# A change to a kernel

A Trainium2 kernel in raw Bass. Each change is traced through the code before it is run; then its result is given, and at the end why.

## The inputs

From the reference program:

~~~python
D_MODEL = 1024
BATCH = 1
SEQ = 512
DEPTH = 2
GRID_W = 64
N_MIXERS = 2
NA_HEADS = 16
NA_HEAD_DIM = D_MODEL // NA_HEADS
NA_KH = 8
NA_KW = 16
DA_HEADS = 8
DA_HEAD_DIM = D_MODEL // (2 * DA_HEADS)
Q_BLOCK = 128
T5_BUCKETS = 32
T5_MAX_DIST = 128
D_FF = 2816
CONV_WIDTH = 3
PLE_DIM = 256
N_NORMS = 5
N_A_LAYERS = (DEPTH + 1) // 2
N_B_LAYERS = DEPTH // 2
EPS = 1e-6
DEPTH_2 = 1
CHUNK = 64
HEAD_DIM = 64
N_MIX_HEADS = D_MODEL // HEAD_DIM
MLA_HEADS = N_MIX_HEADS // 4
RWKV_HEADS = (N_MIX_HEADS - MLA_HEADS) // 2
GDN_HEADS = N_MIX_HEADS - MLA_HEADS - RWKV_HEADS
RWKV_WIDTH = RWKV_HEADS * HEAD_DIM
MLA_WIDTH = MLA_HEADS * HEAD_DIM
GDN_WIDTH = GDN_HEADS * HEAD_DIM
MIX_WIDTH = RWKV_WIDTH + MLA_WIDTH + GDN_WIDTH
RWKV_DECAY_LORA = 64
RWKV_ICLR_LORA = 64
RWKV_GATE_LORA = 128
RWKV_GN_EPS = 64e-5
MLA_NOPE_DIM = 64
MLA_ROPE_DIM = 32
MLA_QK_DIM = MLA_NOPE_DIM + MLA_ROPE_DIM
MLA_V_DIM = HEAD_DIM
MLA_Q_LORA = 256
MLA_KV_LORA = 128
ROPE_BASE = 10000.0
def setup_inputs(seed=0):
    out = dict(first_inputs(seed))
    for name, value in second_inputs(seed + 1).items():
        if name != "x":
            out[name + "_2"] = value
    return out
def setup_inputs(seed=0):
    import zlib
    import numpy as np
    out = dict(_drawn_inputs(seed))
    spreads = {}
    factors = {'t5_table': 3.665,
     'ffn_conv_b': 3.503,
     'rwkv_w2_2': 8.0,
     'rwkv_a0_2': 8.0,
     'rwkv_k_k_2': 2.976,
     'rwkv_k_a_2': 2.774,
     'rwkv_gn_g_2': 8.0,
     'rwkv_gn_b_2': 53.357,
     'mla_q_norm_g_2': 8.0,
     'mla_w_uq_2': 2.777,
     'mla_kv_norm_g_2': 8.0,
     'mla_q_qk_g_2': 8.0,
     'mla_k_qk_g_2': 8.0,
     'gdn_o_norm_g_2': 7.171,
     'ln_ffn_g_2': 4.636,
     'rwkv_r_k_2': 2.807}
    for name, (base, spread) in spreads.items():
        noise = np.random.default_rng([zlib.crc32(name.encode()), seed]).standard_normal(out[name].shape)
        drawn = base * np.exp(spread * noise) if base else spread * noise
        out[name] = jnp.asarray(drawn.astype(out[name].dtype))
    for name, factor in factors.items():
        out[name] = (out[name] * factor).astype(out[name].dtype)
    return out
~~~

## The kernel

This version passes the check below. Parts that the changes do not touch are left out, as marked.

~~~python
import math
from collections import namedtuple
from contextlib import ExitStack
import numpy as np
import concourse.bass as bass
from concourse import mybir
F32 = mybir.dt.float32
F32R = mybir.dt.float32r
I32 = mybir.dt.int32
ALU = mybir.AluOpType
ACT = mybir.ActivationFunctionType
AX = mybir.AxisListType
LN_EXP = "natural_log_exp_and_others"
P = 128
S = 512
TT = S // P
# ... lines 17 to 33 left out
CHUNK = 64
NCH = S // CHUNK
MIX_T = 3
MLA_HEADS, MLA_QK, MLA_NOPE, MLA_ROPE = 4, 96, 64, 32
# ... lines 38 to 50 left out
    at = 0
# ... lines 52 to 62 left out
def _consts():
    at = 0
    for name, n in (("ident", P), ("ones", P), ("heads", P),
                    ("strict_low", CHUNK), ("incl_up", CHUNK), ("up0", 2 * CHUNK), ("up1", 2 * CHUNK), ("levels", 6 * CHUNK), ("mla_mask", P),
                    ("restart", S), ("row_sel", 6 * CHUNK), ("pair_sel", 3 * P), ("ident2", CHUNK)):
# ... lines 68 to 71 left out
def constants():
    c = np.zeros((P, N_CONSTS), np.float32)
    def put(name, a):
        at, n = CONSTS[name]
        c[:a.shape[0], at:at + a.shape[1]] = a
    i = np.arange(P)
    same = (i[:, None] // CHUNK) == (i[None, :] // CHUNK)
# ... lines 79 to 85 left out
    for lv in range(6):
        w = 1 << lv
# ... lines 88 to 98 left out
    pair = np.zeros((P, 3, P), np.float32)
    for t in range(3):
        pair[64 + 2 * t + i // CHUNK, t, i] = 1.0
    put("pair_sel", pair.reshape(P, -1))
    put("ident2", (i[:, None] % CHUNK == np.arange(CHUNK)[None]).astype(np.float32))
# ... lines 104 to 107 left out
def mla_constants():
    c = np.zeros((P, N_MLA_CONSTS), np.float32)
    def put(name, a):
        at, n = MLA_CONSTS[name]
# ... lines 112 to 118 left out
    half = MLA_ROPE // 2
    rot = np.zeros((MLA_ROPE, MLA_ROPE), np.float32)
    for r in range(half):
        rot[half + r, r] = -1.0
        rot[r, half + r] = 1.0
# ... lines 124 to 127 left out
    put("freq", np.tile(f, P // half)[:, None])
# ... lines 129 to 148 left out
    def c(self, name, rows=slice(0, P)):
        at, n = CONSTS[name]
        return self.const[rows, at:at + n]
    def p(self, name, j=0, rows=slice(0, P)):
        return self.par[rows, PARAMS[name] + j:PARAMS[name] + j + 1]
    def refill(self, sp, n, after=0):
# ... lines 155 to 167 left out
class Stage:
# ... lines 169 to 186 left out
    def ps(self, name, shape):
        return self.ctx.enter_context(self.k.nc.psum_tensor(f"{self.name}_{name}", shape, F32))
class Splitter:
# ... lines 190 to 195 left out
        self.more = []
# ... lines 197 to 208 left out
    def split_chunk(self, dve, turn, c):
        k, g = self.k, self.g0 + c
        dve.wait_ge(self.w_rounded, turn * RING + (c + 1))
        dve.tensor_tensor(self.w_lo[:, c % self.slots, :], k.ring[:, g % RING, :], self.w_hi[:, c % self.slots, :].bitcast(F32),
                          ALU.subtract).then_inc(k.chunk_split, 1)
    def round_rhs(self, act, src, slot):
        act.activation(self.hi(slot), src, ACT.Copy).then_inc(self.rhs_rounded, 1)
    def split_rhs(self, dve, src, slot, ready):
        dve.wait_ge(self.rhs_rounded, ready)
        dve.tensor_tensor(self.lo(slot), src, self.hi(slot).bitcast(F32),
                          ALU.subtract).then_inc(self.rhs_split, 1)
# ... lines 220 to 243 left out
class Front:
    def __init__(self, k, st, splitter, rhs=None, pre=None, ms=None):
        self.k, self.s, self.rhs, self.pre = k, splitter, rhs, pre
        if pre:
            self.ms = ms if ms is not None else st.ps("ms", [P, 2, S])
# ... lines 249 to 271 left out
    def vector(self, dve):
        k, s = self.k, self.s
        s.split_chunk(dve, 0, 0)
        for j in range(DT):
            if self.pre:
                dve.wait_ge(s.rhs_rounded, j + 1)
                dve.scalar_tensor_tensor(out=s.r_lo[:, j, :], in0=k.X[:, j, :], scalar=k.p(self.pre, j),
                                         in1=s.r_hi[:, j, :].bitcast(F32), op0=ALU.mult,
                                         op1=ALU.subtract).then_inc(s.rhs_split, 1)
# ... lines 281 to 340 left out
def down_steps(eng, n, rhs, split, more=0, between=None):
# ... lines 342 to 359 left out
def project(k, name, n_tiles, rhs, evacuation, pre=None):
    with Stage(k, name) as st:
        sp_ = Splitter(k, st, DT)
        front = Front(k, st, sp_, rhs, pre)
        acc = st.ps("acc", [P, 4, S])
# ... lines 365 to 416 left out
def up_down(k, name, n_up, n_down, evacuation, mid, pre):
    with Stage(k, name) as st:
        sp_ = Splitter(k, st, DT, DT + 2)
        banks = st.ps("banks", [P, 8, S])
# ... lines 421 to 573 left out
def neighborhood(k, st, sp_, banks, sb, rhs, out):
# ... lines 575 to 598 left out
    def half(h):
        return slice(64 * h, 64 * h + 64)
# ... lines 601 to 623 left out
    def tensor(pe, wo):
# ... lines 625 to 642 left out
        def scores(t, part):
# ... lines 644 to 647 left out
            for b in range(2):
                for h in range(2):
                    mm = pe.matmul(s_ps[:, h, b, :], qb[half(h), t % 2, (2 * part + b) * P:(2 * part + b + 1) * P],
                                   window(kb[half(h), t % 2, :], 2 * part + b), start=True, stop=True)
# ... lines 652 to 665 left out
        def weigh(t):
            pe.wait_ge(t_free, turn_of(t, 3))
            pe.wait_ge(out_split, t) if t else pe.wait_ge(rstd_done, 1)
            for b in range(NB):
                for part in range(2):
                    for h in range(2):
                        mm = pe.matmul(o_ps[half(h), b, :], vt[:, 2 * b + part, half(h)], et[:, h, 2 * b + part, :],
# ... lines 673 to 728 left out
    def vector(dve):
# ... lines 730 to 774 left out
        def heads_lo(t):
            dve.wait_ge(o_out, t + 1)
            dve.tensor_tensor(by_block(sp_.lo(out[t])), o_ps.rearrange("p b (r c) -> p b r c", c=QC),
                              by_block(sp_.hi(out[t])).bitcast(F32), ALU.subtract).then_inc(out_split, 1)
        split(0)
        for j in range(DT):
            dve.wait_ge(sp_.rhs_rounded, j + 1)
            dve.scalar_tensor_tensor(out=sp_.lo(rhs[j]), in0=k.X[:, j, :], scalar=k.p("g00", j), in1=sp_.hi(rhs[j]).bitcast(F32),
                                     op0=ALU.mult, op1=ALU.subtract).then_inc(sp_.rhs_split, 1)
# ... lines 784 to 889 left out
def differential(k, st, sp_, banks, sb, rhs, out, at, rhs_at):
# ... lines 891 to 935 left out
    def half(m):
        return slice(64 * m, 64 * m + 64)
# ... lines 938 to 959 left out
    def tensor(pe, wo):
# ... lines 961 to 983 left out
        def score(n):
# ... lines 985 to 991 left out
            for part, (q, key) in enumerate(((qh, kh), (qh, kl), (ql, kh))):
                for m in range(2):
                    mm = pe.matmul(s_ps[:, m, :], q[half(m), h % 2, i * P:i * P + P], key[half(m), h % 2, :], start=part == 0, stop=part == 2)
# ... lines 995 to 1059 left out
    def vector(dve):
# ... lines 1061 to 1076 left out
        def split_qk(c):
            kind, h = ORDER[c]
            if kind < 2:
                dve.wait_ge(qk_rounded, ROUNDED.index(c) + 1)
                dve.tensor_tensor(lo[kind][:, h % 2, :], (qb, kb)[kind][:, h % 2, :], hi[:, 2 * kind + h % 2, :].bitcast(F32), ALU.subtract).then_inc(qk_split, 1)
# ... lines 1082 to 1110 left out
        def heads_lo(h):
            dve.wait_ge(out_rounded, h + 1)
            dve.tensor_tensor(sp_.lo(out[h]), heads[:, h % 2, :], sp_.hi(out[h]).bitcast(F32), ALU.subtract).then_inc(out_split, 1)
# ... lines 1114 to 1117 left out
        for n in range(NBLK + 1):
            if n == 0:
# ... lines 1120 to 1124 left out
                link(dve.tensor_tensor(nlam[:, 1:2], lexp[:, 1:2], lexp[:, 0:1], ALU.subtract))
# ... lines 1126 to 1232 left out
    def lo_x(dve, j):
        dve.wait_ge(sp_.rhs_rounded, rhs_at + j + 1)
        dve.scalar_tensor_tensor(out=sp_.lo(rhs[j]), in0=k.X[:, j, :], scalar=k.p("g10", j), in1=sp_.hi(rhs[j]).bitcast(F32),
                                 op0=ALU.mult, op1=ALU.subtract).then_inc(sp_.rhs_split, 1)
# ... lines 1237 to 1242 left out
def layer_tail(k, st, sp_, banks, pt, sb, layer, wo_slot, one, two, att, nxt):
# ... lines 1244 to 1290 left out
    def tensor(pe):
        def weights(c):
            pe.wait_ge(k.chunk_split, g0 + c + 1)
        def wo(pe, j, first, end):
# ... lines 1295 to 1298 left out
            for b in range(first, end):
                mm = sp_.multiply(pe, banks[:, j % 4, :], WO + j, b, wo_slot[b], b == 0, b == DT - 1)
                if j == DT - 1 and b == 3:
                    for pair in range(3):
                        pe.wait_ge(s["wo_gathered"], pair + 1)
                        pe.matmul(banks[:, 6, :], k.c("ones"), k.H[:, 2 * pair, :], start=pair == 0, stop=False)
# ... lines 1305 to 1375 left out
        for pair in range(2):
            pe.wait_ge(s["out_gathered"], pair + 1)
            pe.matmul(out(0), k.c("ones"), k.H[:, 2 * pair, :], start=pair == 0, stop=False)
# ... lines 1379 to 1382 left out
        for pair in range(2, 4):
            pe.wait_ge(s["out_gathered"], pair + 1)
            mm = pe.matmul(out(0), k.c("ones"), k.H[:, 2 * pair, :], start=False, stop=pair == 3)
# ... lines 1386 to 1488 left out
    def vector(dve):
        def split_embedding(at, n):
            for b in range(PLE_T):
                dve.wait_ge(s["pt_rounded"], n + b + 1)
                dve.tensor_tensor(sp_.lo(at[b]), pt[:, b, :], sp_.hi(at[b]).bitcast(F32),
                                  ALU.subtract).then_inc(s["pt_split"], 1)
        def lo(norm, j):
            dve.wait_ge(sp_.rhs_rounded, RHS + (DT if norm == 0 else 2 * DT + FT) + j + 1)
            dve.scalar_tensor_tensor(out=sp_.lo(slot(norm, j)), in0=k.X[:, j, :], scalar=k.p(gains[norm][1], j),
                                     in1=sp_.hi(slot(norm, j)).bitcast(F32), op0=ALU.mult,
                                     op1=ALU.subtract).then_inc(sp_.rhs_split, 1)
# ... lines 1500 to 1545 left out
        def gather(pair):
            dve.wait_ge(s["out_squared"], 2 * pair + 2)
            dve.tensor_tensor(k.H[:, 2 * pair, :], k.H[:, 2 * pair, :], k.H[:, 2 * pair + 1, :], ALU.add).then_inc(s["out_gathered"], 1)
# ... lines 1549 to 1586 left out
def layers(k):
    with Stage(k, "l") as st:
        sp_ = Splitter(k, st, DT, DT + 2)
        banks = st.ps("banks", [P, 8, S])
# ... lines 1591 to 1597 left out
        def under(prefix, ctx):
            return lambda name, shape, dt=F32: ctx.enter_context(k.nc.sbuf_tensor(f"{prefix}_{name}", shape, dt))
# ... lines 1600 to 1641 left out
def mixer_inputs(k, pi, kr, bi, ki, pc, rows2, cols):
    order = in2_order()
    shifted = [c for c in range(IN_T) if order[c] not in (MISC, G_GATE, G_GATE + 1, G_GATE + 2, M_Q, M_Q + 1, M_KV)]
    with Stage(k, "in2") as st:
        sp_ = Splitter(k, st, DT, slots=IN_SLOTS)
        acc = st.ps("acc", [P, 4, S])
        side = st.ps("side", [P, 4, S])
# ... lines 1649 to 1661 left out
        names = ("bank_free", "raw_done", "copied", "mixed", "conv", "lora_loaded", "prep", "chain", "tanh_done", "sigmoid_done", "lora_done",
# ... lines 1663 to 1673 left out
        with k.nc.Block() as block:
# ... lines 1675 to 1846 left out
            def _(dve):
                link = linker(dve, s["chain"])
# ... lines 1849 to 1873 left out
                def decays(i):
# ... lines 1875 to 1880 left out
                    dve.tensor_tensor(ld, cw, ld, ALU.subtract).then_inc(s["cum"], 1)
# ... lines 1882 to 1905 left out
                def decay_sums():
# ... lines 1907 to 1914 left out
                    dve.tensor_tensor(gl.rearrange("p (c l) -> p c l", l=CHUNK),
                                      g3[:, :, CHUNK - 1:CHUNK].broadcast_to([6, NCH, CHUNK]), g3, ALU.subtract).then_inc(s["gl_done"], 1)
# ... lines 1917 to 1939 left out
                    if c == 16:
                        decay_inputs()
                    if c in range(20, 26):
                        normalise(c - 20)
                    if c == 21:
                        decay_sums()
                    elif c == 25:
                        dve.wait_ge(s["cols_ps"], 1)
                        link(dve.tensor_copy(cols[:, 0:96], bank_c[:, 0:96]))
                        dve.tensor_tensor(cols[:, 96:120], cols[:, 24:48], cols[:, 48:72], ALU.mult).then_inc(s["cols_done"], 1)
                dve.wait_ge(s["cols_done"], 1)
                dve.wait_ge(s["bank_free"], IN_T)
        k.g += IN_T
def chunk_operators(k, pi, bi, kr, ki, mt, n0, pc, el, rows, cols):
    U8 = 2 * TT
    LV = 5
    HALF = TT * CHUNK
    PAIRS = 2 * MIX_T
    with Stage(k, "ops") as st:
        slot = [k.H[:, j, :].rearrange("p (u m) -> p u m", m=CHUNK) for j in range(8)]
        A, T, U = slot[0:2], slot[2:4], slot[4:6]
        XT, M = slot[6], slot[7]
        ar = st.sb("ar", [P, 2, U8, 2, CHUNK])
        kx = st.sb("kx", [P, 2, U8, P])
        wu = st.sb("wu", [P, U8, P])
        di = st.sb("di", [P, NCH, CHUNK])
        akr = st.sb("akr", [P, 2, U8, 2, CHUNK])
        v_tok = st.sb("v_tok", [P, 2, TT, P])
        b_tok = st.sb("b_tok", [P, TT, P])
        ki_tok = st.sb("ki_tok", [P, TT, P])
# ... lines 1970 to 1980 stand in the diff
        DIAG = ((0, 0), (1, 1)), ((0, 1), (1, 0))
        def delta(i):
            return i >= MIX_T
        def bank(i, n):
            if i == 0 and n < 6:
                n = (n + 4) % 6
            return SETUP[((0, 9, 20, 31, 42, 51)[i] + n) % 3]
        def key_bank(i, n):
            return SETUP[((18, 29, 40)[i] + n) % 3]
        def keys(i):
            return pi[:, G_K + i - MIX_T, :] if delta(i) else bi[:, i, :]
        def values(i):
            return pi[:, (G_V if delta(i) else R_V) + i % MIX_T, :]
        def end(i):
            return el[:, i - MIX_T, :] if delta(i) else pc[:, i, :]
        def b_of(i):
            return v_tok[:, i % 2, :, :] if delta(i) else b_tok[:, :, :]
        def tiles(x):
            return x.rearrange("p (t s) -> p t s", s=P)
        def units(bk):
# ... lines 2001 to 2006 stand in the diff
            return mask.unsqueeze(1).broadcast_to([P, n, CHUNK])
        def level(lv):
            return k.c("levels")[:, lv * CHUNK:(lv + 1) * CHUNK]
        def chunk_of(t, c):
            return slice(t * P + c * CHUNK, t * P + c * CHUNK + CHUNK)
        with k.nc.Block() as block:
            @block.tensor
            def _(pe):
                def turn(src, bk, done):
                    for t in range(TT):
                        mm = pe.transpose(units(bk)[:, t, :], src(t), k.c("ident"))
                    mm.then_inc(s[done], 1)
                def by_keys(lhs, rhs, banks, cols):
                    for t in range(TT):
                        for pair in DIAG:
                            for h, c in pair:
                                mm = pe.matmul(ps[half(c), banks[h], t * cols:(t + 1) * cols], lhs(h, t, c), rhs(h, t, c), start=True, stop=True)
                    return mm
                def setup_rows(i):
                    bb = k.c("pair_sel", slice(64, 70))[:, (i - MIX_T) * P:(i - MIX_T + 1) * P]
                    if i == MIX_T:
                        pe.wait_ge(s["x1_out"], MIX_T)
                    elif i == MIX_T + 1:
                        pe.wait_ge(s["ar_out"], 2 * MIX_T + 2)
                    else:
                        pe.wait_ge(s["a_out"], 2 * i)
                    pe.matmul(ps[:, bank(i, 0), :], bb, rows[1][64:70, :], start=True, stop=True).then_inc(s["bb_done"], 1)
                    if i < MIX_T + 2:
                        pe.wait_ge(s["key_out"], (3, 5)[i - MIX_T])
                    else:
                        pe.wait_ge(s["ar_out"], 2 * i - 1)
                    pe.matmul(ps[:, bank(i, 1), :], bb, rows[2][64:70, :], start=True, stop=True).then_inc(s["bb_done"], 1)
                def setup_tokens(i):
                    if delta(i):
# ... lines 2041 to 2043 left out
                        else:
                            pe.wait_ge(s["ar_out"], 2 * i)
                        for h in range(2):
                            for c in range(2):
                                mm = pe.matmul(ps[half(c), bank(i, 2), h * HALF:(h + 1) * HALF],
# ... lines 2049 to 2055 left out
                    else:
                        if i == 0:
                            pe.wait_ge(s["a_out"], 2)
# ... lines 2059 to 2063 left out
                        if i == 0:
                            pe.wait_ge(s["ar_out"], 1)
# ... lines 2066 to 2068 left out
                def setup_a(i):
# ... lines 2070 to 2080 left out
                    by_keys(lambda h, t, c: kr[half(h), i % MIX_T, t, 0, c * CHUNK:(c + 1) * CHUNK],
                            lambda h, t, c: keys(i)[half(h), chunk_of(t, c)], (bank(i, n), bank(i, n + 1)), CHUNK).then_inc(s["a_ps"], 1)
                def setup_ar(i):
# ... lines 2084 to 2089 left out
                    pe.wait_ge(s["a_out"], 2 * i + 1)
                    by_keys(lambda h, t, c: keys(i)[half(h), chunk_of(t, c)],
                            lambda h, t, c: kr[half(h), i % MIX_T, t, :, c * CHUNK:(c + 1) * CHUNK], (bank(i, n), bank(i, n + 1)), P).then_inc(s["ar_ps"], 1)
                def setup_akr(i):
                    if i:
                        pe.wait_ge(s["a_out"], 2 * i + 2)
                        pe.wait_ge(s["ar_out"], 2 * i + 1)
                    else:
                        pe.wait_ge(s["ar_out"], 2)
                        pe.wait_ge(s["tok_out"], 1)
                    by_keys(lambda h, t, c: ki[half(h), i, chunk_of(t, c)],
                            lambda h, t, c: kr[half(h), i, t, :, c * CHUNK:(c + 1) * CHUNK], (bank(i, 6), bank(i, 7)), P).then_inc(s["akr_ps"], 1)
                def setup_x1(i):
                    pe.wait_ge(s["ar_out"], 2 * i + 2)
# ... lines 2104 to 2106 left out
                    for u in range(U8):
                        h, t = divmod(u, TT)
                        for c in range(2):
                            mm = pe.matmul(compact(bank(i, 8))[half(c), u, :], akr[half(c), i % 2, u, 0, :], v_tok[half(c), i % 2, t, half(h)],
                                           start=True, stop=True)
                    mm.then_inc(s["x1_ps"], 1)
                def setup_keys(i):
# ... lines 2114 to 2116 left out
                    else:
                        pe.wait_ge(s["a_out"], 2 * (i + 1) + 2)
                    turn(lambda t: keys(i)[:, t * P:t * P + P], key_bank(i, 0), "keys_turned")
                    pe.wait_ge(s["scaled"], 2 * i + 2)
                    if i == 2:
                        pe.wait_ge(s["ar_out"], 2 * (i + 1) + 1)
                    turn(lambda t: ki[:, i, t * P:t * P + P], key_bank(i, 1), "keys_turned")
                def finish_wu(i):
                    pe.wait_ge(s["u_out"], LV * (i + 1))
# ... lines 2126 to 2129 left out
                    for t in range(TT):
                        for h in range(2):
                            u = TT * h + t
                            for c in range(2):
                                mm = pe.matmul(units(F0 + h)[half(c), t, :], U[i % 2][half(c), u, :], kx[half(c), i % 2, u, :], start=True, stop=True)
                    mm.then_inc(s["wu_ps"], 1)
                def finish_qm(i):
                    pe.wait_ge(s["wu_out"], 2 * i + 2)
                    for t in range(TT):
                        for pair in DIAG:
                            for c, h in pair:
                                pe.matmul(ps[half(h), F0 + c, t * CHUNK:(t + 1) * CHUNK], wu[half(c), TT * h + t, 0:64], ar[half(c), i % 2, TT * h + t, 1, :],
# ... lines 2142 to 2144 left out
                    for t in range(TT):
                        for pair in DIAG:
                            for c, h in pair:
                                mm = pe.matmul(ps[half(h), F0 + c, HALF + t * 64:HALF + (t + 1) * 64], wu[half(c), TT * h + t, 0:64],
                                               b_of(i)[half(c), t, half(h)], start=True, stop=True)
                    mm.then_inc(s["qm_ps"], 1)
                def finish_yn(i):
                    pe.wait_ge(s["q_out"], i + 1)
                    pe.wait_ge(s["mt_out"], i + 1)
                    if not delta(i):
                        pe.wait_ge(s["key_out"], 2 * i + 2)
                    for t in range(TT):
                        for pair in DIAG:
                            if not delta(i):
                                for c, h in pair:
                                    pe.matmul(ps[half(h), F0 + c, t * CHUNK:(t + 1) * CHUNK], v_tok[half(c), i % 2, t, half(h)], akr[half(c), i % 2, TT * h + t, 1, :],
                                              start=True, stop=False)
                            for c, h in pair:
                                pe.matmul(ps[half(h), F0 + c, t * CHUNK:(t + 1) * CHUNK], wu[half(c), TT * h + t, 64:128], ar[half(c), i % 2, TT * h + t, 1, :],
                                          start=delta(i), stop=True)
                    for t in range(TT):
                        for pair in DIAG:
                            if not delta(i):
                                for c, h in pair:
                                    pe.matmul(ps[half(h), F0 + c, HALF + t * 64:HALF + (t + 1) * 64], ki_tok[half(c), t, half(h)], v_tok[half(c), i % 2, t, half(h)],
                                              start=True, stop=False)
                            for c, h in pair:
                                mm = pe.matmul(ps[half(h), F0 + c, HALF + t * 64:HALF + (t + 1) * 64], b_of(i)[half(c), t, half(h)], wu[half(c), TT * h + t, 64:128],
                                               start=delta(i), stop=True)
                    mm.then_inc(s["yn_ps"], 1)
# ... lines 2175 to 2189 stand in the diff
                    pe.wait_ge(s["xt_out"], n + 1)
# ... lines 2191 to 2211 stand in the diff
                    else:
                        setup_akr(0)
                    invert_p(i, 0)
                    if i:
                        finish_qm(i - 1)
                    else:
                        setup_x1(0)
                    if nxt and delta(i + 1):
                        setup_rows(i + 1)
                    invert_x(i, 1)
                    if i:
                        finish_yn(i - 1)
                    invert_p(i, 1)
                    if nxt:
                        setup_tokens(i + 1)
                    invert_x(i, 2)
                    if nxt:
                        setup_a(i + 1)
                    invert_p(i, 2)
                    if nxt:
                        setup_ar(i + 1)
                    invert_x(i, 3)
                    if nxt and not delta(i + 1):
                        setup_akr(i + 1)
                    invert_p(i, 3)
                    invert_x(i, 4)
                    if nxt and not delta(i + 1):
                        setup_x1(i + 1)
                    invert_p(i, 4)
# ... lines 2241 to 2246 left out
            def _(act):
# ... lines 2248 to 2250 left out
                def tokens(i):
# ... lines 2252 to 2256 left out
                    if i >= 2:
                        act.wait_ge(s["wu_ps"], i - 1)
# ... lines 2259 to 2265 left out
                def x1(i):
                    act.wait_ge(s["x1_ps"], i + 1)
                    act.activation(kx[:, i % 2, :, 64:128], compact(bank(i, 8)), ACT.Copy).then_inc(s["x1_out"], 1)
                def keys_out(i):
                    act.wait_ge(s["keys_turned"], 2 * i + 1)
                    if i:
                        act.wait_ge(s["yn_ps"], i)
                    act.activation(b_of(i), units(key_bank(i, 0)), ACT.Copy).then_inc(s["key_out"], 1)
                    act.wait_ge(s["keys_turned"], 2 * i + 2)
                    act.activation(ki_tok[:, :, :], units(key_bank(i, 1)), ACT.Copy).then_inc(s["key_out"], 1)
                def wu_out(i):
                    act.wait_ge(s["wu_ps"], i + 1)
                    if i:
                        act.wait_ge(s["yn_ps"], i)
                    both = ps[:, F0:F1 + 1, :].rearrange("p h (t d) -> p (h t) d", d=P)
                    if delta(i):
                        act.activation(wu[:, :, 64:128], both[:, :, 64:128], ACT.Copy).then_inc(s["wu_out"], 1)
                        act.activation(wu[:, :, 0:64], both[:, :, 0:64], ACT.Copy, scale=-1.0).then_inc(s["wu_out"], 1)
                    else:
                        act.activation(wu[:, 0:TT, :], both[:, 0:TT, :], ACT.Copy, scale=-1.0).then_inc(s["wu_out"], 1)
                        act.activation(wu[:, TT:U8, :], both[:, TT:U8, :], ACT.Copy, scale=-1.0).then_inc(s["wu_out"], 1)
                def yn_out(i):
                    act.wait_ge(s["yn_ps"], i + 1)
                    two = ps[:, F0:F1 + 1, :]
                    act.activation(values(i).rearrange("p (t c l) -> p c t l", c=2, l=CHUNK),
                                   two[:, :, 0:HALF].rearrange("p c (t l) -> p c t l", l=CHUNK), ACT.Copy).then_inc(s["yn_out"], 1)
                    act.activation(n0[:, i, :, :].rearrange("p (t c) d -> p c t d", c=2),
                                   two[:, :, HALF:S].rearrange("p c (t d) -> p c t d", d=64), ACT.Copy).then_inc(s["yn_out"], 1)
                def xt_out(i, lv):
                    n = LV * i + lv
                    act.wait_ge(s["xt_ps"], n + 1)
# ... lines 2297 to 2303 stand in the diff
                    nxt = i + 1 < PAIRS
                    xt_out(i, 0)
                    if i:
                        wu_out(i - 1)
                    else:
                        x1(0)
                    if nxt and delta(i + 1):
                        queries(i + 1)
                    xt_out(i, 1)
                    if i:
                        yn_out(i - 1)
                    if nxt:
                        tokens(i + 1)
                    xt_out(i, 2)
                    xt_out(i, 3)
                    xt_out(i, 4)
                    if nxt and not delta(i + 1):
                        x1(i + 1)
                    if not delta(i):
                        keys_out(i)
                wu_out(PAIRS - 1)
                yn_out(PAIRS - 1)
            @block.gpsimd
            def _(pool):
                def diagonal(i):
                    if i:
                        pool.wait_ge(s["mt_out"], i)
                    if delta(i):
                        pool.wait_ge(s["rows_out"], 2 * (i - MIX_T) + 2)
                    pool.tensor_tensor(di[:, :, :], k.c("ident2").unsqueeze(1).broadcast_to([P, NCH, CHUNK]),
                                       end(i).unsqueeze(2).broadcast_to([P, NCH, CHUNK]), ALU.mult).then_inc(s["di_done"], 1)
                def decay_masks(i):
                    pool.wait_ge(s["exped"], 2 * (i - MIX_T) + 2)
                    pool.tensor_tensor(dec[:, :, :], dec[:, :, :], over(k.c("strict_low")), ALU.mult).then_inc(s["dmask"], 1)
                    pool.tensor_tensor(dect[:, :, :], dect[:, :, :], over(k.c("incl_up")), ALU.mult).then_inc(s["dmask"], 1)
# ... lines 2339 to 2345 left out
                def mask(i, lv):
                    n = LV * i + lv
                    if n:
                        pool.wait_ge(s["xt_ps"], n)
                    if lv == 0:
                        pool.wait_ge(s["a_out"], 2 * i + 2)
                    pool.tensor_tensor(M, A[i % 2], over(level(lv + 1)), ALU.mult).then_inc(s["masked"], 1)
# ... lines 2353 to 2370 left out
            def _(dve):
# ... lines 2372 to 2374 left out
                def delta_rows(i):
                    n = i - MIX_T
                    dve.wait_ge(s["bb_done"], 2 * n + 1)
                    dve.tensor_tensor(kr[:, n, :, 0, :], tiles(keys(i)), tiles(ps[:, bank(i, 0), :]), ALU.mult).then_inc(s["kb_out"], 1)
                    dve.wait_ge(s["bb_done"], 2 * n + 2)
                    dve.wait_ge(s["keys_turned"], 2 * n + 2)
                    dve.tensor_tensor(ki[:, n, :], pi[:, G_Q + n, :], ps[:, bank(i, 1), :], ALU.mult).then_inc(s["rows_out"], 1)
                    dve.tensor_copy(end(i), ps[:, bank(i, 1), CHUNK - 1:S:CHUNK]).then_inc(s["rows_out"], 1)
                def tokens(i):
                    n = i - MIX_T
                    row = ps[:, bank(i, 2), :].rearrange("p (h t l) -> p h t l", h=2, l=CHUNK)
                    dve.wait_ge(s["row_ps"], n + 1)
                    dve.wait_ge(s["yn_ps"], i - 1)
                    if n:
                        dve.wait_ge(s["a_out"], 2 * i)
                    dve.tensor_tensor(dec.rearrange("p (h t) l -> p h t l", h=2), row, spread(i, 0), ALU.subtract).then_inc(s["dif_done"], 1)
                    dve.wait_ge(s["dif_done"], n + 1)
                    if n:
                        dve.wait_ge(s["ar_out"], 2 * i)
# ... lines 2394 to 2396 left out
                    dve.wait_ge(s["wu_ps"], i - 1)
# ... lines 2398 to 2403 left out
                def a_out(i):
                    n = 5 if delta(i) else 2
                    dve.wait_ge(s["a_ps"], i + 1)
                    if delta(i):
                        dve.wait_ge(s["dmask"], 2 * (i - MIX_T) + 1)
                    if i >= 2:
                        dve.wait_ge(s["masked"], LV * (i - 1))
                    for h in range(2):
                        c = slice(TT * h, TT * h + TT)
                        dve.tensor_tensor(A[i % 2][:, c, :], ps[:, bank(i, n + h), 0:HALF].rearrange("p (t m) -> p t m", m=CHUNK),
                                          dec[:, c, :] if delta(i) else over(k.c("strict_low"), TT), ALU.mult).then_inc(s["a_out"], 1)
                def with_mask(i, src, dst, mask, done):
                    for h in range(2):
                        dve.tensor_tensor(dst[:, i % 2, TT * h:TT * h + TT, :, :], units(src[h]).rearrange("p t (k l) -> p t k l", k=2),
                                          mask.rearrange("p (k l) -> p k l", k=2).unsqueeze(1).broadcast_to([P, TT, 2, CHUNK]),
                                          ALU.mult).then_inc(s[done], 1)
                def ar_out(i):
                    dve.wait_ge(s["ar_ps"], i + 1)
                    if i >= 2:
                        dve.wait_ge(s["yn_ps"], i - 1)
                    if delta(i):
                        dve.wait_ge(s["dmask"], 2 * (i - MIX_T) + 2)
                        for h in range(2):
                            c = slice(TT * h, TT * h + TT)
                            dve.tensor_tensor(ar[:, i % 2, c, :, :], units(bank(i, 7 + h)).rearrange("p t (k l) -> p t k l", k=2),
                                              dect[:, c, :].unsqueeze(2).broadcast_to([P, TT, 2, CHUNK]), ALU.mult).then_inc(s["ar_out"], 1)
                    else:
                        with_mask(i, (bank(i, 4), bank(i, 5)), ar, k.c("up0"), "ar_out")
                def akr_out(i):
                    dve.wait_ge(s["akr_ps"], i + 1)
                    if i >= 2:
                        dve.wait_ge(s["yn_ps"], i - 1)
                    with_mask(i, (bank(i, 6), bank(i, 7)), akr, k.c("up1"), "akr_out")
                def init(i):
                    dve.wait_ge(s["a_out"], 2 * i + 2)
# ... lines 2439 to 2462 stand in the diff
                    if not delta(i):
                        dve.wait_ge(s["scaled"], 2 * i + 2)
                        dve.wait_ge(s["keys_turned"], 2 * i + 1)
                    two = ps[:, F0:F1 + 1, :]
                    if delta(i):
                        dve.wait_ge(s["rows_out"], 2 * (i - MIX_T) + 1)
                        queries = ki[:, i - MIX_T, :].rearrange("p (t c l) -> p t c l", c=2, l=CHUNK)
                    else:
                        queries = kr[:, i, :, 1, :].rearrange("p t (c l) -> p t c l", c=2)
                    dve.tensor_tensor(keys(i).rearrange("p (t c l) -> p t c l", c=2, l=CHUNK),
                                      two[:, :, 0:HALF].rearrange("p c (t l) -> p t c l", l=CHUNK), queries, ALU.add).then_inc(s["q_out"], 1)
                    dve.wait_ge(s["di_done"], i + 1)
                    dve.tensor_tensor(mt[:, i, :, :].rearrange("p (t c) d -> p t c d", c=2),
                                      two[:, :, HALF:S].rearrange("p c (t d) -> p t c d", d=64),
                                      di[:, :, :].rearrange("p (t c) d -> p t c d", c=2), ALU.add).then_inc(s["mt_out"], 1)
                a_out(0)
                ar_out(0)
# ... lines 2480 to 2485 stand in the diff
                    if i:
                        qm_out(i - 1)
                    if nxt and delta(i + 1):
                        delta_rows(i + 1)
                    update(i, 1)
                    if nxt and delta(i + 1):
                        tokens(i + 1)
                    if nxt:
                        a_out(i + 1)
                    update(i, 2)
                    if nxt:
                        ar_out(i + 1)
                        if not delta(i + 1):
                            akr_out(i + 1)
                    update(i, 3)
                    if nxt:
                        init(i + 1)
                    update(i, 4)
                qm_out(PAIRS - 1)
                dve.wait_ge(s["mt_out"], PAIRS)
class Latent:
    def __init__(self, pi, bi, ki, kr, ms):
        flat = kr[:, :, :, :, :].rearrange("p a b c d -> p (a b c d)")
        self.uq = flat[:, 0:768].rearrange("p (b m) -> p b m", b=2)
        self.ukv = flat[:, 768:1280]
        self.mc = flat[:, 1280:1280 + N_MLA_CONSTS]
        at = 1280 + N_MLA_CONSTS
        self.gq = flat[:, at:at + 2]
        self.col = flat[:, at + 2:at + 2 + TT]
# ... lines 2515 to 2521 left out
    def c(self, name, rows=slice(0, P)):
        at, n = MLA_CONSTS[name]
        return self.mc[rows, at:at + n]
def recurrence(k, mt, n0, qt, y0, pi, la):
# ... lines 2526 to 2528 left out
    with Stage(k, "rec") as st:
        state = st.sb("state", [P, NCH, NP, CHUNK])
        s_ps = st.ps("s_ps", [P, 2, S])
        y_ps = st.ps("y_ps", [P, 2, S])
        ready, stepped, y_done, added = (st.sem(n) for n in ("ready", "stepped", "y_done", "added"))
        loaded, weights_loaded, squared, scaled, silued, gq_done, trig, chain, sin_done, summed = (st.sem(n) for n in (
            "loaded", "weights_loaded", "squared", "scaled", "silued", "gq_done", "trig", "chain", "sin_done", "summed"))
        with k.nc.Block() as block:
# ... lines 2537 to 2598 left out
            def _(dve):
                link = linker(dve, chain)
# ... lines 2601 to 2639 left out
def mixer_tail(k, pi, y, la):
    with Stage(k, "mt") as st:
        sp_ = Splitter(k, st, DT, slots=OUT_SLOTS)
        a = st.ps("a", [P, 5, S])
# ... lines 2644 to 2647 left out
        names = ("mean_done", "squared", "var_done", "ln_done", "rs_done", "o_mid", "o_done", "out_done", "a_ps", "a_out", "qk_sq", "v_ps", "v_out",
# ... lines 2649 to 2669 left out
        with k.nc.Block() as block:
# ... lines 2671 to 2674 left out
            def _(pe):
# ... lines 2676 to 2680 left out
                def up(u):
                    pe.wait_ge(s["a_out"], u - 2)
# ... lines 2683 to 2688 left out
                def key_rope(u):
                    pe.wait_ge(s["a_out"], u - 2)
                    pe.matmul(va(u), la.c("rep" if u == 8 else "rot_rep", r32), misc, start=True, stop=True).then_inc(s["a_ps"], 1)
                def query_rope():
                    pe.wait_ge(s["a_out"], 8)
# ... lines 2694 to 2713 left out
                def out_a(m, part):
                    if part == 0:
                        if m >= 2:
                            pe.wait_ge(s["added"], m - 1)
                        else:
                            pe.wait_ge(s["a_out"], 11)
# ... lines 2720 to 2829 left out
            def _(act):
                def ln(w):
# ... lines 2832 to 2838 left out
                    if w == 6:
                        act.wait_ge(s["a_out"], 6)
                    elif w == 9:
                        act.wait_ge(s["a_out"], 8)
# ... lines 2843 to 2847 left out
                def head_square(n):
                    src = (q + key[0:2] + [misc])[n]
                    dst = nsq[n] if n < 5 else nsq[5][r32, :]
                    if n < 5:
                        act.wait_ge(s["a_out"], 3 + n + 1)
# ... lines 2853 to 2899 left out
                for w in range(3, 6):
                    act.wait_ge(s["a_out"], w - 2)
# ... lines 2902 to 2946 left out
            def _(dve):
                link = linker(dve, s["inverted"])
                def evacuate(u):
                    dve.wait_ge(s["a_ps"], u + 1)
                    dst = (q + key)[u - 3]
                    dve.tensor_tensor(dst, va(u), la.rs_q if u < 6 else la.rs_kv, ALU.mult).then_inc(s["a_out"], 1)
# ... lines 2953 to 2998 left out
                for n in range(MIX_T):
                    dve.wait_ge(s["a_ps"], n + 1)
                    dve.scalar_tensor_tensor(out=y[n], in0=va(n), scalar=-1.0 / 64, in1=y[n], op0=ALU.mult, op1=ALU.add).then_inc(s["a_out"], 1)
# ... lines 3002 to 3014 left out
                dve.scalar_tensor_tensor(out=t2[:, 0, :], in0=va(8), scalar=k.p("k_qk", 1), in1=cs, op0=ALU.mult, op1=ALU.mult).then_inc(s["a_out"], 1)
                dve.wait_ge(s["a_ps"], 10)
                dve.tensor_tensor(t2[:, 1, :], va(9), sn, ALU.mult).then_inc(s["a_out"], 1)
                dve.wait_ge(s["a_out"], 10)
# ... lines 3019 to 3024 left out
                dve.tensor_tensor(t2[:, 1, :], va(10), sn, ALU.mult).then_inc(s["a_out"], 1)
                dve.wait_ge(s["a_out"], 11)
# ... lines 3027 to 3041 left out
                for n in range(2 * TT):
# ... lines 3043 to 3052 left out
                    if n == TT + 1:
                        dve.wait_ge(sp_.rhs_rounded, 7)
                        dve.tensor_tensor(sp_.r_lo[:, 3, :], o_ps[:, 0, :], sp_.r_hi[:, 3, :].bitcast(F32), ALU.subtract).then_inc(sp_.rhs_split, 1)
                dve.wait_ge(sp_.rhs_rounded, 8)
                dve.tensor_tensor(sp_.r_lo[:, 4, :], o_ps[:, 1, :], sp_.r_hi[:, 4, :].bitcast(F32), ALU.subtract).then_inc(sp_.rhs_split, 1)
# ... lines 3058 to 3123 left out
def lay_out(i):
# ... lines 3125 to 3151 left out
    def put(name, v):
        v = v.reshape(-1, P).T
# ... lines 3154 to 3177 left out
    row = np.arange(GRID_H)[None, None, :, None]
# ... lines 3179 to 3185 left out
    half = T5_BUCKETS // 2
    exact = half // 2
    n = np.abs(rel)
    nf = np.maximum(n, 1).astype(np.float32)
    large = exact + (np.log(nf / np.float32(exact)) / np.float32(math.log(T5_MAX_DIST / exact))
                     * np.float32(half - exact)).astype(np.int32)
    bucket = np.where(rel > 0, half, 0) + np.where(n < exact, n, np.minimum(large, half - 1))
# ... lines 3193 to 3197 left out
    return {
        "xT": i["x"][0].T, "pT": i["p"][:, 0].transpose(0, 2, 1), "weights": weights, "params": params,
# ... lines 3200 to 3203 left out
def kernel(**inputs):
# ... lines 3205 to 3213 left out
    return np.ascontiguousarray(r.results[0]["outT"].T)[None]
~~~

## The check

Each version is built for the chip and then run in the instruction-level simulator with its race detector on. The run must end, and the outputs must be finite and agree with the reference within bounds. A version can fail by a data race, a semaphore race, a deadlock, NaN or inf, wrong values, a read of memory that it has not written, or a refusal by the build. The simulator fills memory that was never written with NaN and refuses most reads of bytes that still belong to an earlier tile.

## Change 1, to the kernel above

~~~diff
--- before.py
+++ after.py
@@ -1970,11 +1970,11 @@
         decays = akr[:, 1, :, :, :].rearrange("p u k l -> p (u k) l")
         dec, dect = decays[:, 0:U8, :], decays[:, U8:2 * U8, :]
         ps = st.ps("ps", [P, 8, S])
-        XT_B, P_B, PT_B = 0, 1, 2
+        P_B = 2
         SETUP = (3, 4, 7)
         F0, F1 = 5, 6
         names = ("turned", "tok_out", "keys_turned", "key_out", "a_ps", "a_out", "ar_ps", "ar_out", "akr_ps", "akr_out", "x1_ps", "x1_out", "masked",
-                 "t_init", "u_init", "chain", "xt_ps", "xt_out", "p_ps", "t_out", "pt_ps", "u_out", "wu_ps", "wu_out", "qm_ps",
+                 "t_init", "u_init", "turned_u", "chain", "xt_ps", "xt_out", "p_ps", "t_out", "pt_ps", "u_out", "wu_ps", "wu_out", "qm_ps",
                  "q_out", "mt_out", "yn_ps", "yn_out", "row_ps", "dif_done", "clamped", "exped", "dmask", "scaled", "di_done",
                  "bb_done", "kb_out", "rows_out", "queries_out", "cols_out")
         s = {n: st.sem(n) for n in names}
@@ -2001,6 +2001,16 @@
             return ps[:, bk, :].rearrange("p (t s) -> p t s", s=P)
         def compact(bk):
             return ps[:, bk, :].rearrange("p (u m) -> p u m", m=CHUNK)
+        def xt_ps(h, t):
+            return ps[:, h, t * CHUNK:(t + 1) * CHUNK]
+        def pt_ps(h, t):
+            return ps[:, h, HALF + t * CHUNK:HALF + (t + 1) * CHUNK]
+        def all_xt():
+            return ps[:, 0:2, 0:HALF]
+        def all_pt():
+            return ps[:, 0:2, HALF:S]
+        def by_head(x):
+            return x.rearrange("p (h t) m -> p h (t m)", h=2)
         def half(h):
             return slice(64 * h, 64 * h + 64)
         def over(mask, n=U8):
@@ -2175,15 +2185,15 @@
                 def invert_x(i, lv):
                     n = LV * i + lv
                     pe.wait_ge(s["masked"], n + 1)
-                    if lv:
+                    if n:
                         pe.wait_ge(s["u_out"], n)
-                    else:
+                    if lv == 0:
                         pe.wait_ge(s["u_init"], i + 1)
-                        if i:
-                            pe.wait_ge(s["xt_out"], n)
-                    for u in range(U8):
-                        for c in range(2):
-                            mm = pe.matmul(compact(XT_B)[half(c), u, :], M[half(c), u, :], U[i % 2][half(c), u, :], start=True, stop=True)
+                    for t in range(TT):
+                        for pair in DIAG:
+                            for c, h in pair:
+                                u = TT * h + t
+                                mm = pe.matmul(xt_ps(h, t)[half(c ^ h)], M[half(c), u, :], U[i % 2][half(c), u, :], start=True, stop=True)
                     mm.then_inc(s["xt_ps"], 1)
                 def invert_p(i, lv):
                     n = LV * i + lv
@@ -2191,21 +2201,32 @@
                     if lv:
                         pe.wait_ge(s["t_out"], 4 * i + lv)
                     else:
-                        pe.wait_ge(s["t_init"], i + 1)
-                    for u in range(U8):
-                        for c in range(2):
-                            mm = pe.matmul(compact(PT_B)[half(c), u, :], T[i % 2][half(c), u, :], XT[half(c), u, :], start=True, stop=True)
+                        pe.wait_ge(s["t_init"], 2 * i + 2)
+                    for t in range(TT):
+                        for pair in DIAG:
+                            for c, h in pair:
+                                u = TT * h + t
+                                mm = pe.matmul(pt_ps(h, t)[half(c)], T[i % 2][half(c ^ h), u, :], XT[half(c ^ h), u, :], start=True, stop=True)
                     mm.then_inc(s["pt_ps"], 1)
                     if lv < LV - 1:
                         for u in range(U8):
                             for c in range(2):
                                 mm = pe.matmul(compact(P_B)[half(c), u, :], XT[half(c), u, :], T[i % 2][half(c), u, :], start=True, stop=True)
                         mm.then_inc(s["p_ps"], 1)
+                def turn_u(i):
+                    pe.wait_ge(s["u_init"], i + 1)
+                    if i:
+                        pe.wait_ge(s["t_out"], 4 * i)
+                    for u in range(TT, U8):
+                        for c in range(2):
+                            mm = pe.matmul(compact(P_B)[half(1 - c), u, :], U[i % 2][half(c), u, :], k.c("ident2", half(c)), start=True, stop=True)
+                    mm.then_inc(s["turned_u"], 1)
                 setup_a(0)
                 setup_ar(0)
                 setup_tokens(0)
                 for i in range(PAIRS):
                     nxt = i + 1 < PAIRS
+                    turn_u(i)
                     invert_x(i, 0)
                     if i:
                         finish_wu(i - 1)
@@ -2297,7 +2318,7 @@
                     if n:
                         act.wait_ge(s["pt_ps"], n)
                         act.wait_ge(s["p_ps"], 4 * i + lv)
-                    act.activation(XT, compact(XT_B), ACT.Copy).then_inc(s["xt_out"], 1)
+                    act.activation(by_head(XT), all_xt(), ACT.Copy).then_inc(s["xt_out"], 1)
                 act.preload_act_table_set(LN_EXP)
                 tokens(0)
                 for i in range(PAIRS):
@@ -2439,24 +2460,30 @@
                     if i >= 2:
                         dve.wait_ge(s["wu_ps"], i - 1)
                         dve.wait_ge(s["pt_ps"], LV * (i - 1))
-                    dve.tensor_tensor(T[i % 2], A[i % 2], over(level(0)), ALU.mult).then_inc(s["chain"], 1)
+                    t0 = T[i % 2][:, 0:TT, :]
+                    dve.tensor_tensor(t0, A[i % 2][:, 0:TT, :], over(level(0), TT), ALU.mult).then_inc(s["chain"], 1)
                     dve.wait_ge(s["ar_out"], 2 * i + 2)
                     if delta(i):
                         dve.tensor_tensor(U[i % 2], ar[:, i % 2, :, 0, :], over(k.c("up0")[:, 0:CHUNK]), ALU.mult).then_inc(s["chain"], 1)
                     chained = i + max(i - MIX_T, 0)
                     dve.wait_ge(s["chain"], chained + 1)
-                    dve.tensor_tensor(T[i % 2], over(k.c("ident2")), T[i % 2], ALU.subtract).then_inc(s["t_init"], 1)
+                    dve.tensor_tensor(t0, over(k.c("ident2"), TT), t0, ALU.subtract).then_inc(s["t_init"], 1)
                     if delta(i):
                         dve.wait_ge(s["chain"], chained + 2)
                     dve.tensor_tensor(U[i % 2], over(k.c("ident2")), U[i % 2] if delta(i) else ar[:, i % 2, :, 0, :], ALU.subtract).then_inc(s["u_init"], 1)
+                def turned_out(i):
+                    dve.wait_ge(s["turned_u"], i + 1)
+                    if i >= 2:
+                        dve.wait_ge(s["pt_ps"], LV * (i - 1))
+                    dve.tensor_copy(T[i % 2][:, TT:U8, :], compact(P_B)[:, TT:U8, :]).then_inc(s["t_init"], 1)
                 def update(i, lv):
                     n = LV * i + lv
                     dve.wait_ge(s["pt_ps"], n + 1)
                     dve.wait_ge(s["u_out"], n) if lv else dve.wait_ge(s["u_init"], i + 1)
-                    dve.tensor_tensor(U[i % 2], U[i % 2], compact(PT_B), ALU.subtract).then_inc(s["u_out"], 1)
+                    dve.tensor_tensor(by_head(U[i % 2]), by_head(U[i % 2]), all_pt(), ALU.subtract).then_inc(s["u_out"], 1)
                     if lv < LV - 1:
                         dve.wait_ge(s["p_ps"], 4 * i + lv + 1)
-                        dve.wait_ge(s["t_out"], 4 * i + lv) if lv else dve.wait_ge(s["t_init"], i + 1)
+                        dve.wait_ge(s["t_out"], 4 * i + lv) if lv else dve.wait_ge(s["t_init"], 2 * i + 2)
                         dve.tensor_tensor(T[i % 2], T[i % 2], compact(P_B), ALU.subtract).then_inc(s["t_out"], 1)
                 def qm_out(i):
                     dve.wait_ge(s["qm_ps"], i + 1)
@@ -2480,6 +2507,7 @@
                 init(0)
                 for i in range(PAIRS):
                     nxt = i + 1 < PAIRS
+                    turned_out(i)
                     if i == 0:
                         akr_out(0)
                     update(i, 0)
~~~

### Trace

1. The diff in order.
 - Constants: `XT_B, P_B, PT_B = 0, 1, 2` becomes `P_B = 2`. The semaphore `turned_u` is added.
 - Helpers: `xt_ps`/`all_xt` cover columns 0:256 of banks 0 and 1, `pt_ps`/`all_pt` cover columns 256:512 of the same banks, and `by_head` is a view [P, 2, 256].
 - `invert_x`: waits change, and output goes to `xt_ps(h, t)[half(c ^ h)]`.
 - `invert_p`: waits `t_init` 2i+2, PT goes to `pt_ps(h, t)[half(c)]`, and P stays in the compact layout, now in bank 2.
 - `turn_u(i)`: new PE matmuls into bank 2, columns 256:512.
 - ACT `xt_out`: reads `all_xt()` into `by_head(XT)`.
 - DVE: `init` makes only the first TT units of T, `turned_out` copies the other half, and `update` reads `all_pt()` and waits `t_init` 2i+2.

2. Algebra and row placement. A matmul gives lhsT.T @ rhs. With U = T^T, XT = M^T U, PT = T^T XT and P = XT^T T.
 - For h = 0, `half(c ^ h)` is `half(c)`, as before.
 - For h = 1, chunk c of XT lands in rows half(1-c). `invert_p` takes `T[i % 2][half(c ^ h), u, :]` and `XT[half(c ^ h), u, :]`, both at 1-c, and writes `pt_ps(h, t)[half(c)]`. PT is therefore back in U's order.
 - P uses physical half(c) of XT and of T, and writes physical half(c), so T keeps its swapped order.
 - M, A and U remain unswapped, and `finish_wu` reads `U[i % 2][half(c), u, :]` unswapped. The layouts agree.

3. Is T's second half right at the start? `turn_u` multiplies `U[i % 2][half(c), u, :]` by `k.c("ident2", half(c))`. Rows of ident2 are identity modulo 64, so the result is U^T, placed in half(1-c). That is the swapped order wanted for units 4 to 7. U starts as identity minus the masked transposed operator and the old T as identity minus the masked operator, so U^T is that T up to rounding. `turned_out` copies `compact(P_B)[:, TT:U8, :]`, all 128 rows and four units, which the eight matmuls wrote in full. The values close.

4. Shapes. HALF is 4·64 = 256. `all_xt()` is [128, 2, 256]. `by_head(XT)` turns [128, 8, 64] with h=2 into [128, 2, 256], and merging t and m is contiguous because the slot is one row of 512. Unit u = 4h + t maps to head h, column 64t, which matches `xt_ps(h, t)`. `update` has one PSUM input and one SBUF input; the Trainium skill's PSUM page allows at most one tensor input from PSUM on VectorE. Both writes to SBUF are fp32. A read across two banks also occurs in `two[:, :, 0:HALF]`, and nothing here is a matmul output across a bank.

5. Can two row tiles meet in one bank and quadrant? In `invert_x` the order per t is (c,h) = (0,0), (1,1), (0,1), (1,0):
 - row tile 0 to bank 0 half 0;
 - row tile 1 to bank 1 half 0;
 - row tile 0 to bank 1 half 1;
 - row tile 1 to bank 0 half 1.
 In PT the row tile is c ^ h: 0 to bank 0 half 0, 0 to bank 1 half 1, 1 to bank 1 half 0, 1 to bank 0 half 1. Each bank-and-half is fed by the same row tile in both. Bank 2 does change: `turn_u` feeds half 1 from row tile 0, while P feeds half 1 from row tile 1. P(i,0) comes after `pe.wait_ge(s["t_init"], 2 * i + 2)`, hence after the copy that waited for `turned_u`. The earlier P(i-1,3) is finished before `pe.wait_ge(s["t_out"], 4 * i)` passes. The change of tile is ordered.

6. XT and PT now share banks: does any engine read them while PE writes?
 - ACT reads XT after `xt_ps` n+1. The next PE write to banks 0 and 1 is PT, after `pe.wait_ge(s["xt_out"], n + 1)`. The PE work in between goes to banks 3, 4, 7 or 5, 6.
 - DVE reads PT after `pt_ps` n+1. The next write is `invert_x` n+1, behind `u_out` n+1 in global numbering.
 - At lv 0 of i = 1, n = 5 and `if n: pe.wait_ge(s["u_out"], n)` asks for 5, which is `update(0, 4)`. At i = 5, n = 25, the value after five pairs. At n = 0 nothing has been read.
 - P follows PT on the PE in bank 2 while DVE reads banks 0 and 1, so those are different banks.
 The dropped `xt_out` wait was already met inside `invert_p` n-1. The PSUM page says `first_mm` clears bits, not data, over the bank; every matmul here starts and stops at once, so no partial sum is lost.

7. Bank 2 reuse. `turn_u(i)` waits for 4i `t_out`, i.e. `update(i-1, 3)`, the last reader of P in that pair (lv 4 makes no P). For i = 0 it is the first writer. P(i,0) is held by `t_init` 2i+2. P(i,lv) is held by `t_out` 4i+lv. DVE reads in each case follow `turned_u` or `p_ps`.

8. `t_init` counts. `init(0)` gives 1, `turned_out(0)` 2, `init(1)` 3 inside trip 0, `turned_out(1)` 4 at trip 1, finally `turned_out(5)` 12. All come from DVE. Could `init(i+1)` satisfy the wait for pair i early? It is issued after `update(i, 3)`, which itself followed `t_init` 2i+2. No.

9. T and U hazards. T[i % 2] was last read by PT(i-2, 4), whose count is 5(i-2)+5 = 5(i-1); both `init` and `turned_out` wait `pt_ps` at that value for i ≥ 2. U is read by `turn_u(i)` after `u_init` i+1, and is next rewritten by `update(i, 0)` after `pt_ps` 5i+1, later on the in-order PE. XT is overwritten after `pt_ps` n and `p_ps` 4i+lv, covering all earlier readers. The `chain` increments remain one per pair plus one per delta pair, so `chained` is still right.

10. Could DVE and PE wait on each other? In trip 0, `init(0)` precedes `turned_out(0)`; PE passes `turn_u(0)` on `u_init` 1, then `setup_akr(0)` feeds `akr_out(0)`. In trip 2, `init(2)` and `update(1, 3)` are issued in DVE trip 1, before `update(1, 4)`. So `turn_u(2)` can run, `turned_out(2)` follows, then `invert_x(2, 0)` with `u_out` 10. The new DVE wait sits just before `update(i, 0)`, which already waited on later PE work. At i = 5, `turn_u(5)` needs `t_out` 20 and `u_init` 6, both produced in trip 4. PE lines after `invert_p(i, 4)` are left out; that part cannot be checked line by line, but DVE already had to wait for PE to get past it.

11. Legality. The matmuls take both operands from the same half of SBUF and write PSUM at partition 0 or 64, and each output is 64 columns in one bank. One more semaphore is small against the 256 on the core, of which some are reserved, and no SBUF or PSUM tile is added.

12. Forecast. The riskiest new access is the PE rewriting banks 0 and 1 for XT of the next pair while DVE may still read PT there; `if n: pe.wait_ge(s["u_out"], n)` closes it. The bank 2 double use is closed by `t_out` 4i and `t_init` 2i+2. No fault was found, and the version is expected to pass.

Verdict before the run: it passes the check (chance of passing: 90 in 100).

### Result

The version passed the check. It also gave the right result on a Trainium2 chip.

## Why change 1 passed

A near version failed with a data race:

~~~text
PsumBankConflict: PSUM bank conflict (core 0): PE WRITE(ops_ps) and the earlier PE WRITE(ops_ps) both use PSUM bank 1, partitions 64-95, and nothing orders them: the earlier instruction is PE instruction #6821 and engine PE is only synchronized with PE instructions through #6811. PSUM collision: two Tensor Engine matmuls from different row tiles (stationary operands at SBUF partitions 64 and 0, tiling mode 64x64) write the same PSUM bank quadrant (partitions 64-127 and 64-127) without ordering. The PE array runs different row tiles of one tiling mode concurrently; on trn2 this is NRT error 1004 (PSUM_COLLISION) at 4 or more fp32 columns per matmul and silently wrong sums at 1-2 columns.
[cut]
~~~

From that version to this one (the hunks that bear on the fault; one other is left out):

~~~diff
--- before.py
+++ after.py
@@ -1971,14 +1971,13 @@
         dec, dect = decays[:, 0:U8, :], decays[:, U8:2 * U8, :]
         ps = st.ps("ps", [P, 8, S])
-        XT_B, P_B, PT_B = 0, 1, 2
+        P_B = 2
         SETUP = (3, 4, 7)
         F0, F1 = 5, 6
         names = ("turned", "tok_out", "keys_turned", "key_out", "a_ps", "a_out", "ar_ps", "ar_out", "akr_ps", "akr_out", "x1_ps", "x1_out", "masked",
-                 "t_init", "u_init", "u_turned", "chain", "xt_ps", "xt_out", "p_ps", "t_out", "pt_ps", "u_out", "wu_ps", "wu_out", "qm_ps",
+                 "t_init", "u_init", "turned_u", "chain", "xt_ps", "xt_out", "p_ps", "t_out", "pt_ps", "u_out", "wu_ps", "wu_out", "qm_ps",
                  "q_out", "mt_out", "yn_ps", "yn_out", "row_ps", "dif_done", "clamped", "exped", "dmask", "scaled", "di_done",
                  "bb_done", "kb_out", "rows_out", "queries_out", "cols_out")
         s = {n: st.sem(n) for n in names}
         DIAG = ((0, 0), (1, 1)), ((0, 1), (1, 0))
-        QUADS = tuple((h, c) for h in range(2) for c in range(2))
         def delta(i):
             return i >= MIX_T
@@ -2003,4 +2002,14 @@
         def compact(bk):
             return ps[:, bk, :].rearrange("p (u m) -> p u m", m=CHUNK)
+        def xt_ps(h, t):
+            return ps[:, h, t * CHUNK:(t + 1) * CHUNK]
+        def pt_ps(h, t):
+            return ps[:, h, HALF + t * CHUNK:HALF + (t + 1) * CHUNK]
+        def all_xt():
+            return ps[:, 0:2, 0:HALF]
+        def all_pt():
+            return ps[:, 0:2, HALF:S]
+        def by_head(x):
+            return x.rearrange("p (h t) m -> p h (t m)", h=2)
         def half(h):
             return slice(64 * h, 64 * h + 64)
@@ -2177,14 +2186,13 @@
                     n = LV * i + lv
                     pe.wait_ge(s["masked"], n + 1)
-                    if lv:
+                    if n:
                         pe.wait_ge(s["u_out"], n)
-                    else:
+                    if lv == 0:
                         pe.wait_ge(s["u_init"], i + 1)
-                        if i:
-                            pe.wait_ge(s["xt_out"], n)
                     for t in range(TT):
-                        for h, c in QUADS:
-                            u = TT * h + t
-                            mm = pe.matmul(compact(XT_B)[half(c ^ h), u, :], M[half(c), u, :], U[i % 2][half(c), u, :], start=True, stop=True)
+                        for pair in DIAG:
+                            for c, h in pair:
+                                u = TT * h + t
+                                mm = pe.matmul(xt_ps(h, t)[half(c ^ h)], M[half(c), u, :], U[i % 2][half(c), u, :], start=True, stop=True)
                     mm.then_inc(s["xt_ps"], 1)
                 def invert_p(i, lv):
@@ -2194,9 +2202,10 @@
                         pe.wait_ge(s["t_out"], 4 * i + lv)
                     else:
-                        pe.wait_ge(s["t_init"], i + 1)
+                        pe.wait_ge(s["t_init"], 2 * i + 2)
                     for t in range(TT):
-                        for h, c in QUADS:
-                            u = TT * h + t
-                            mm = pe.matmul(compact(PT_B)[half(c), u, :], T[i % 2][half(c ^ h), u, :], XT[half(c ^ h), u, :], start=True, stop=True)
+                        for pair in DIAG:
+                            for c, h in pair:
+                                u = TT * h + t
+                                mm = pe.matmul(pt_ps(h, t)[half(c)], T[i % 2][half(c ^ h), u, :], XT[half(c ^ h), u, :], start=True, stop=True)
                     mm.then_inc(s["pt_ps"], 1)
                     if lv < LV - 1:
@@ -2209,9 +2218,8 @@
                     if i:
                         pe.wait_ge(s["t_out"], 4 * i)
-                    for t in range(TT):
-                        for h, c in QUADS:
-                            u = TT * h + t
-                            mm = pe.matmul(compact(P_B)[half(c ^ h), u, :], U[i % 2][half(c), u, :], k.c("ident2", half(c)), start=True, stop=True)
-                    mm.then_inc(s["u_turned"], 1)
+                    for u in range(TT, U8):
+                        for c in range(2):
+                            mm = pe.matmul(compact(P_B)[half(1 - c), u, :], U[i % 2][half(c), u, :], k.c("ident2", half(c)), start=True, stop=True)
+                    mm.then_inc(s["turned_u"], 1)
                 setup_a(0)
                 setup_ar(0)
@@ -2449,24 +2457,32 @@
                     with_mask(i, (bank(i, 6), bank(i, 7)), akr, k.c("up1"), "akr_out")
                 def init(i):
-                    dve.wait_ge(s["ar_out"], 2 * i + 2)
+                    dve.wait_ge(s["a_out"], 2 * i + 2)
                     if i >= 2:
                         dve.wait_ge(s["wu_ps"], i - 1)
+                        dve.wait_ge(s["pt_ps"], LV * (i - 1))
+                    t0 = T[i % 2][:, 0:TT, :]
+                    dve.tensor_tensor(t0, A[i % 2][:, 0:TT, :], over(level(0), TT), ALU.mult).then_inc(s["chain"], 1)
+                    dve.wait_ge(s["ar_out"], 2 * i + 2)
                     if delta(i):
                         dve.tensor_tensor(U[i % 2], ar[:, i % 2, :, 0, :], over(k.c("up0")[:, 0:CHUNK]), ALU.mult).then_inc(s["chain"], 1)
-                        dve.wait_ge(s["chain"], i - MIX_T + 1)
+                    chained = i + max(i - MIX_T, 0)
+                    dve.wait_ge(s["chain"], chained + 1)
+                    dve.tensor_tensor(t0, over(k.c("ident2"), TT), t0, ALU.subtract).then_inc(s["t_init"], 1)
+                    if delta(i):
+                        dve.wait_ge(s["chain"], chained + 2)
                     dve.tensor_tensor(U[i % 2], over(k.c("ident2")), U[i % 2] if delta(i) else ar[:, i % 2, :, 0, :], ALU.subtract).then_inc(s["u_init"], 1)
                 def turned_out(i):
-                    dve.wait_ge(s["u_turned"], i + 1)
+                    dve.wait_ge(s["turned_u"], i + 1)
                     if i >= 2:
                         dve.wait_ge(s["pt_ps"], LV * (i - 1))
-                    dve.tensor_copy(T[i % 2], compact(P_B)).then_inc(s["t_init"], 1)
+                    dve.tensor_copy(T[i % 2][:, TT:U8, :], compact(P_B)[:, TT:U8, :]).then_inc(s["t_init"], 1)
                 def update(i, lv):
                     n = LV * i + lv
                     dve.wait_ge(s["pt_ps"], n + 1)
                     dve.wait_ge(s["u_out"], n) if lv else dve.wait_ge(s["u_init"], i + 1)
-                    dve.tensor_tensor(U[i % 2], U[i % 2], compact(PT_B), ALU.subtract).then_inc(s["u_out"], 1)
+                    dve.tensor_tensor(by_head(U[i % 2]), by_head(U[i % 2]), all_pt(), ALU.subtract).then_inc(s["u_out"], 1)
                     if lv < LV - 1:
                         dve.wait_ge(s["p_ps"], 4 * i + lv + 1)
-                        dve.wait_ge(s["t_out"], 4 * i + lv) if lv else dve.wait_ge(s["t_init"], i + 1)
+                        dve.wait_ge(s["t_out"], 4 * i + lv) if lv else dve.wait_ge(s["t_init"], 2 * i + 2)
                         dve.tensor_tensor(T[i % 2], T[i % 2], compact(P_B), ALU.subtract).then_inc(s["t_out"], 1)
                 def qm_out(i):
~~~

Units 4 to 7 (h = 1) put XT, and T, in the opposite partition half, so a PSUM half can receive matmuls from two row tiles.

The near version did that inside one bank. Its `P_B` was bank 1, and its turning loop wrote `compact(P_B)[half(c ^ h), u, :]` from `U[i % 2][half(c), u, :]` over `QUADS`. There (h, c) = (0, 1) sends row tile 64 to partitions 64-127, and (1, 0) next sends row tile 0 to the same ones. That fits the message's bank 1 and stationary partitions 64 and 0. The message does not name the loop, so the pair is likely. The same mix stood in its XT bank 0 and PT bank 2; the printed message reports neither.

This version turns only `for u in range(TT, U8)`, where `half(1 - c)` always comes from row tile c, and DVE builds the other half of T. `xt_ps(h, t)` and `pt_ps(h, t)` give each head its own bank, so each bank and half has one row tile, the same for XT and PT. Bank 2 changes tile only between `turn_u` and P, ordered by `t_init` 2i+2 and `t_out` 4i.

The rule, from the message and the Trainium skill's PSUM page: different row tiles of one tiling mode may not write one bank and quadrant unordered.

The trace in hindsight. Step 5 decided it: it tabulated row tile, bank and half for XT and PT, found them equal, and ordered the one change of tile, in bank 2. Recounted, the table holds, as do `u_out` 25 at i = 5, `t_init` 12 at the end and `t_out` 20 before `turn_u(5)`. Step 12 ranked the rewriting of banks 0 and 1 as riskiest, while the near run broke on the row tiles of step 5. Step 10 left open the PE lines after `invert_p(i, 4)`; the passing run settles that no deadlock arises there, and the chip run gave the right result.

To carry over. When a change crosses partition halves for some matmuls, tabulate for every PSUM bank and half which stationary half feeds it. Where two row tiles meet in one bank and half, look for a wait that finishes the first before the second starts, or give them separate banks.
